# Two-layer trunk of gated FFNs, top-k latent attention and state-space mixer

A Trainium2 kernel in Tile, and a series of changes to it. Each change is traced through the code, then its result is given.

The kernel runs four gated FFNs, an attention stage and a state-space stage over 256 tokens, with a layernorm after each stage. `Weights` streams weight units from DRAM into f4 tiles and splits each into a high and a low float32r part, so that `mm3` forms a product from three matmuls in PSUM. Each FFN first computes `WIDE` pairs of columns for both token halves, then `seven` forms blocks of four columns from seven products, and `out_pieces` adds output rows into the four `accs()` banks, which `tail` completes and `layernorm` reads. Much of an FFN's vector and scalar work, and the transposes of its results, are deferred through `queue`: each `items()` call emits one list, and `later(f, d)` puts `f` d lists ahead. PSUM tags pmm and ptr have two slots each and the acc tags one, so emission order decides which tile gets a bank first.

## The inputs

The reference program's inputs, by name, type and shape:

~~~text
x: float32 [1, 256, 1024]
ln_g: float32 [2, 3, 1024]
ln_b: float32 [2, 3, 1024]
ffn1_w_in: float32 [2, 1024, 5632]
ffn1_w_out: float32 [2, 2816, 1024]
ffn2_w_in: float32 [2, 1024, 5632]
ffn2_w_out: float32 [2, 2816, 1024]
attn_w_in: float32 [1, 1024, 1864]
attn_kv_norm: float32 [1, 256]
attn_w_uk: float32 [1, 16, 64, 256]
attn_w_uv: float32 [1, 16, 256, 64]
attn_w_out: float32 [1, 1024, 1024]
ssm_w_in: float32 [1, 1024, 5152]
ssm_conv_w: float32 [1, 4, 3072]
ssm_conv_b: float32 [1, 3072]
ssm_dt_bias: float32 [1, 32]
ssm_a_log: float32 [1, 32]
ssm_d: float32 [1, 32]
ssm_norm_g: float32 [1, 2048]
ssm_w_out: float32 [1, 2048, 1024]
~~~

## The kernel

This version passes the check below. Parts that the changes do not touch are left out, as marked.

~~~python
from contextlib import ExitStack
import numpy as np
import concourse.bass as bass
import concourse.tile as tile
from concourse import mybir
from concourse._compat import with_exitstack
from concourse.masks import make_identity
F32 = mybir.dt.float32
F32R = mybir.dt.float32r
AF = mybir.ActivationFunctionType
ALU = mybir.AluOpType
AX = mybir.AxisListType
D = 1024
SEQ = 256
DEPTH = 2
DK = D // 128
FF = 2816
NJ = FF // 128
HEADS = 16
HD = 64
KVR = 256
IH = 8
TOPK = 64
INNER = 2048
SH = 32
SG = 4
ALPHA = (2.0 * DEPTH) ** 0.25
LN_EPS = 1e-5
RMS_EPS = 1e-6
MASKED = -1e30
TAKEN = -3e38
OQ, OC, OQI, OKI, OWI = 0, 1024, 1280, 1792, 1856
OZ, OXS, OB, OCC, ODT = 0, 2048, 4096, 4608, 5120
NA_ATTN = KVR + IH + HD
class Plan:
    def __init__(self):
        self.raws, self.forms = [], []
    def raw(self, a):
        self.raws.append(a)
        return len(self.raws) - 1
    def append(self, a):
        self.forms.append((self.raw(a), None, False))
        return self.forms[-1][0]
    def sum(self, r, other, dma=False):
        self.forms.append((r, other, dma))
WIDE = 2
MOST = 2500
def ffn_plan():
    s = [(4, [[0], [1], [2], [3]]), (8, [[6], [7], [4], [5]]), (12, [[10], [11], [8], [9]]),
         (16, [[14], [15], [12], [13]])]
    return [('S', *a) for a in s] + [('R', 20, []), ('R', 21, [])], [16, 17, 18, 19, 20, 21]
def ffn_units(ws, wi, wo, wide):
    def colblk(c0):
        return wi[:, c0:c0 + 128]
    def ktile(blk):
        n = blk.shape[1]
        return blk.reshape(DK, 128, n).transpose(1, 0, 2)
    def out_unit(j):
        ws.append(wo[j * 128:(j + 1) * 128])
    for w in range(wide):
        j = 2 * w
        blk = np.concatenate([wi[:, j * 128:(j + 2) * 128], wi[:, FF + j * 128:FF + (j + 2) * 128]], axis=1)
        t = ktile(blk)
        for k in range(0, DK, 2):
            ws.append(t[:, k:k + 2].reshape(128, -1))
    def quarter(j, kh):
        blk = np.concatenate([wi[:, j * 128:(j + 2) * 128], wi[:, FF + j * 128:FF + (j + 2) * 128]], axis=1)
        t = ktile(blk)
        return [t[:, k:k + 2].reshape(128, -1) for k in (4 * kh, 4 * kh + 2)]
    steps, last = ffn_plan()
    for kind, j, outs in steps:
        if kind == 'S':
            outs = list(outs)
            def out():
                for o in outs.pop(0):
                    out_unit(o)
            b11 = [ws.append(a) for a in quarter(j, 0)]
            b12 = [ws.raw(a) for a in quarter(j + 2, 0)]
            for i in range(2):
                ws.sum(b11[i], b12[i])
            out()
            b22 = [ws.append(a) for a in quarter(j + 2, 1)]
            for i in range(2):
                ws.sum(b11[i], b22[i])
            out()
            for i in range(2):
                ws.sum(b12[i], b22[i], True)
            b21 = [ws.append(a) for a in quarter(j, 1)]
            out()
            for i in range(2):
                ws.sum(b11[i], b21[i], True)
            out()
        else:
            ws.append(ktile(colblk(j * 128)).reshape(128, -1))
            ws.append(ktile(colblk(FF + j * 128)).reshape(128, -1))
            for o in outs:
                out_unit(o)
    for j in last:
        out_unit(j)
def a_units(ws, blk, per):
    t = blk.reshape(DK, 128, -1).transpose(1, 0, 2)
    for k in range(0, DK, per):
        n = min(per, DK - k)
        ws.append(t[:, k:k + n].reshape(128, -1))
def b_units(ws, wi, c0, n):
    for c in range(c0, c0 + n * 128, 128):
        ws.append(wi[:, c:c + 128].reshape(DK, 128, 128).transpose(1, 0, 2).reshape(128, -1))
def attn_units(ws, wi, uk, uv, wo):
    blk = np.concatenate([wi[:, OC:OC + KVR], wi[:, OWI:OWI + IH], wi[:, OKI:OKI + HD]], axis=1)
    a_units(ws, blk, 3)
    a_units(ws, wi[:, OQI:OQI + 512], 2)
    b_units(ws, wi, OQ, 4)
    ukt = uk.transpose(2, 0, 1).reshape(KVR, HEADS * HD)
    uvt = uv.transpose(1, 0, 2).reshape(KVR, HEADS * HD)
    for w in (ukt, uvt):
        for r in range(2):
            ws.append(w[r * 128:(r + 1) * 128])
    b_units(ws, wi, OQ + 512, 4)
    for k in range(8):
        ws.append(wo[k * 128:(k + 1) * 128])
def ssd_units(ws, wi, wo):
    def zcol(g):
        return wi[:, OZ + g * 512:OZ + (g + 1) * 512]
    def out(g, k0, k1):
        for k in range(4 * g + k0, 4 * g + k1):
            ws.append(wo[k * 128:(k + 1) * 128])
    def xs(g, i0, i1):
        b_units(ws, wi, OXS + g * 512 + i0 * 128, i1 - i0)
    blk = np.concatenate([wi[:, ODT:ODT + SH], zcol(0)], axis=1)
    a_units(ws, blk[:, :272], 3)
    a_units(ws, blk[:, 272:], 3)
    a_units(ws, zcol(1), 2)
    b_units(ws, wi, OB, 8)
    xs(0, 0, 4)
    for g in range(2):
        xs(g + 1, 0, 4)
        a_units(ws, zcol(g + 2), 2)
    for i in range(4):
        xs(3, i, i + 1)
        out(0, i, i + 1)
    for g in range(1, SG):
        out(g, 0, 4)
WARM = 3
FILL = 2
def all_units(v):
    ws = Plan()
    ffn_units(ws, v['ffn1_w_in'][0], v['ffn1_w_out'][0], WIDE)
    attn_units(ws, v['attn_w_in'][0], v['attn_w_uk'][0], v['attn_w_uv'][0], v['attn_w_out'][0])
    ffn_units(ws, v['ffn2_w_in'][0], v['ffn2_w_out'][0], WIDE)
    ffn_units(ws, v['ffn1_w_in'][1], v['ffn1_w_out'][1], WIDE)
    ssd_units(ws, v['ssm_w_in'][0], v['ssm_w_out'][0])
    ffn_units(ws, v['ffn2_w_in'][1], v['ffn2_w_out'][1], WIDE)
    return ws
class Weights:
    def __init__(self, nc, raw_tile, split_pool, src, widths, forms, slots, raws):
        self.nc, self.raw_tile, self.sp, self.src = nc, raw_tile, split_pool, src
        self.widths, self.forms, self.slots, self.raws = widths, forms, slots, raws
        self.offs = np.concatenate([[0], np.cumsum(np.array(widths) * 128)]).tolist()
        self.n, self.nraw = len(forms), len(widths)
        self.loaded = self.summed = self.made = self.done = self.dead = self.debt = 0
        self.defer = False
        self.scale = {}
        self.by_dma = set()
        self.raw, self.hl, self.late = {}, {}, []
        self.uses = {}
        self.added, self.prior = set(), {}
        self.adds = [u for u, f in enumerate(forms) if f[2]]
        last = {}
        for u, f in enumerate(forms):
            self.prior[u] = last.get(f[0], (-1, None))
            last[f[0]] = (u, u)
            if f[1] is not None:
                last[f[1]] = (last.get(f[1], (-1, None))[0], u)
            for r in f[:2]:
                if r is not None:
                    self.uses[r] = self.uses.get(r, 0) + 1
    def parts(self, u):
        w = self.widths[self.forms[u][0]]
        return [(0, w // 2), (w // 2, w // 2)] if u == 0 else [(0, w)]
    def load(self):
# ... lines 181 to 183 left out
        for c, n in self.parts(0) if r == 0 else [(0, w)]:
            self.nc.sync.dma_start(t[:, c:c + n], bass.AP(tensor=self.src.tensor, offset=self.offs[r] + c,
                                                          ap=[[w, 128], [1, n]]))
        self.raw[r] = t
        self.loaded += 1
    def used(self, r):
        self.uses[r] -= 1
        if not self.uses[r]:
            self.raw.pop(r)
            self.dead += 1
    def owe(self, cols):
        self.debt += cols
    def product(self):
        self.debt = max(self.debt - 2400, 0)
    def add(self, u):
        r, other, _ = self.forms[u]
        self.nc.gpsimd.dma_start(self.raw[r], self.raw[other], accum_op=ALU.add)
        self.used(other)
        self.added.add(u)
        self.adds.remove(u)
    def early(self):
        for u in self.adds[:8]:
            r, other, _ = self.forms[u]
            form, use = self.prior[u]
            if max(r, other) < self.loaded and max(form, -1) < self.made and form not in self.late \
                    and (use is None or use < self.summed):
                self.add(u)
    def sum(self):
        u = self.summed
        r, other, dma = self.forms[u]
        while self.loaded <= max(r, other or 0):
            self.load()
        if other is not None and u not in self.added:
            held = [i for i, v in enumerate(self.late) if self.forms[v][0] == r]
            if held:
                self.lows(len(self.late) - 1 - held[-1])
            if dma:
                self.add(u)
            else:
                self.nc.vector.tensor_add(self.raw[r], self.raw[r], self.raw[other])
                self.owe(self.widths[r])
                self.used(other)
        self.summed += 1
    def sums(self, ahead=2):
        self.early()
        while self.summed < min(self.n, self.made + ahead):
            u = self.summed
            form = self.prior[u][0]
            if self.forms[u][1] is not None and u not in self.added and (form >= self.made or form in self.late):
                return
            self.sum()
        self.early()
    def make(self, between=None):
# ... lines 237 to 242 left out
        h = self.sp.tile([128, 1024], F32R, name=f"wh{u}", tag="wh", bufs=self.slots)
        lo = self.sp.tile([128, 1024], F32R, name=f"wl{u}", tag="wl", bufs=self.slots)
# ... lines 245 to 263 left out
    def lows(self, keep=0):
        while len(self.late) > max(keep, 0):
            u = self.late.pop(0)
            h, lo = self.hl[u]
            r = self.forms[u][0]
            raw = self.raw[r]
            for c, n in self.parts(u):
                s = slice(c, c + n)
                if u in self.scale:
                    self.nc.vector.scalar_tensor_tensor(lo[:, s], raw[:, s], self.scale[u], h[:, s].bitcast(F32),
                                                        op0=ALU.mult, op1=ALU.subtract)
                else:
                    self.nc.vector.tensor_sub(lo[:, s], raw[:, s], h[:, s].bitcast(F32))
            self.used(r)
        self.prefetch()
    def prefetch(self):
        while self.loaded < self.nraw and self.loaded < self.dead + self.raws:
            self.load()
    def highs(self, n=1):
        while n and self.made < self.n and self.made < self.done + self.slots:
            self.make()
            n -= 1
    def pump(self, n=1, now=False, most=None):
        now = now or not self.defer
        if not now:
            self.lows()
        while n and self.made < self.n and self.made < self.done + self.slots:
            if most is not None and self.debt > most and self.made > self.done + 5:
                break
            self.make()
            n -= 1
        if now:
            self.lows()
        else:
            self.sums()
    def get(self, u):
        while self.made <= u:
            assert self.made < self.done + self.slots, (u, self.done)
            self.make()
        if u in self.late:
            self.lows(len(self.late) - 1 - self.late.index(u))
        return self.hl[u]
    def retire(self, upto):
        for u in [u for u in self.hl if u < upto]:
            self.free(u)
    def free(self, u):
        self.hl.pop(u)
        self.done += 1
def head_banks(n, per, base=0):
    return [[base + b + p + 2 * i for i in range(per)] for b in range(0, n, 2 * per) for p in range(2)]
def bcast_rows(ap, off, n):
    return bass.AP(tensor=ap.tensor, offset=ap.offset + off, ap=[[0, 128], [1, n]])
@with_exitstack
def trunk_kernel(ctx: ExitStack, tc: tile.TileContext, widths, forms, x, ln_g, ln_b, wts, kvg, convp,
                 dt_bias, a_log, d_skip, norm_g, out):
    nc = tc.nc
    SLOTS, RAWS = 10, 4
    consts = ctx.enter_context(tc.tile_pool(name="consts", bufs=1))
    ring = ctx.enter_context(tc.tile_pool(name="ring", bufs=1))
    wk = ctx.enter_context(tc.tile_pool(name="wk", bufs=1))
    dram = ctx.enter_context(tc.tile_pool(name="dram", bufs=1, space=bass.MemoryType.DRAM))
    psum = ctx.enter_context(tc.tile_pool(name="psum", bufs=1, space=bass.MemoryType.PSUM))
    ctx.enter_context(tc.manual_schedule())
    cnt = [0]
    def nm(s):
        cnt[0] += 1
        return f"{s}_{cnt[0]}"
    def f4(s):
        return wk.tile([128, 1024], F32, name=nm(s), tag="f4", bufs=12)
    def f2(s):
        return wk.tile([128, 512], F32, name=nm(s), tag="f2", bufs=9)
    def f1(s):
        return wk.tile([128, 256], F32, name=nm(s), tag="f1", bufs=6)
    def r2(s):
        return wk.tile([128, 512], F32R, name=nm(s), tag="r2", bufs=10)
    def tiny(s, n=32):
        return wk.tile([128, n], F32, name=nm(s), tag=f"tiny{n}", bufs=14 if n == 32 else 4)
    def consts_w(s):
        return wk.tile([128, 64], F32, name=nm(s), tag="sp" + s, bufs=1)
    def pmm():
        return psum.tile([128, 512], F32, name=nm("pmm"), tag="pmm", bufs=2)
    spare = [0]
    def pspare(n):
        spare[0] = (spare[0] + 1) % (n + 2)
        if spare[0] < 2:
            return pmm()
        a, b = divmod(spare[0] - 2, 2)
        return psum.tile([128, 512], F32, name=nm("psp"), tag=f"acc{a}{b}", bufs=1)
    def ptr():
        return psum.tile([128, 512], F32, name=nm("ptr"), tag="ptr", bufs=2)
    W = Weights(nc, f4, ring, wts, widths, forms, SLOTS, RAWS)
    xs_ = [consts.tile([128, D], F32, name=f"x{t}") for t in range(2)]
    def load_x(eng, t, hf):
        c = slice(hf * 512, (hf + 1) * 512)
        eng.dma_start(xs_[t][:, c], x[0, t * 128:(t + 1) * 128, c])
# ... lines 359 to 366 left out
    half = consts.tile([128, 1], F32, name="half")
    nc.vector.memset(half, 0.5)
    nc.scalar.activation(half, half, AF.Silu)
    ident = consts.tile([128, 128], F32, name="ident")
    make_identity(nc, ident)
    warm = ptr()
    def warm_up(n):
        for i in range(n):
            nc.tensor.transpose(warm[:, (i % 4) * 128:(i % 4 + 1) * 128], ident, ident)
    warm_up(10)
    tri = consts.tile([128, 128], F32, name="tri")
# ... lines 378 to 380 left out
    after = consts.tile([128, 128], F32, name="after")
# ... lines 382 to 384 left out
    cbias = consts.tile([128, 128], F32, name="cbias")
# ... lines 386 to 388 left out
    mhalf = consts.tile([128, 1], F32, name="mhalf")
    nc.gpsimd.memset(mhalf, -0.5)
    kvg_sb = consts.tile([128, 2], F32, name="kvg_sb")
    nc.gpsimd.dma_start(kvg_sb, kvg)
    convp_sb = consts.tile([128, 5, 24], F32, name="convp_sb")
    nc.gpsimd.dma_start(convp_sb, convp)
    dtb = consts.tile([128, SH], F32, name="dtb")
    nc.gpsimd.dma_start(dtb, bcast_rows(dt_bias, 0, SH))
    al = consts.tile([128, SH], F32, name="al")
    nc.gpsimd.dma_start(al, bcast_rows(a_log, 0, SH))
    ng_sb = consts.tile([128, 16], F32, name="ng_sb")
    nc.gpsimd.dma_start(ng_sb, norm_g)
    dsk = consts.tile([128, SH], F32, name="dsk")
    nc.gpsimd.dma_start(dsk, bcast_rows(d_skip, 0, SH))
    def rsqrt_pool(src, eps, scale=1.0):
        n = src.shape[1]
        e = tiny("rse")
        nc.gpsimd.tensor_scalar(e[:, :n], src, float(scale), float(eps), op0=ALU.mult, op1=ALU.add)
        o = tiny("rs")
        nc.gpsimd.tensor_tensor(o[:, :n], e[:, :n], mhalf.to_broadcast([128, n]) if n > 1 else mhalf, op=ALU.pow)
        return o[:, :n]
    def split_psum(H, L, ps):
        nc.scalar.copy(H, ps)
        nc.vector.tensor_sub(L, ps, H.bitcast(F32))
    def mm3(ps, lh, ll, rh, rl, first, last, on=False):
        nc.tensor.matmul(ps, lh, rh, start=first, stop=False, skip_group_check=on)
        nc.tensor.matmul(ps, lh, rl, start=False, stop=False, skip_group_check=on)
        nc.tensor.matmul(ps, ll, rh, start=False, stop=last, skip_group_check=on)
    class XT:
        def __init__(self, ff=False):
            self.ff, self.ps, self.forms = ff, {}, {}
            self.HL = wk.tile([128, DK, 2 * SEQ], F32R, name=nm("xT"), tag="xT", bufs=1)
            self.H, self.L = self.HL[:, :, :SEQ], self.HL[:, :, SEQ:]
        def fill(self, t, hfs=(0, 1)):
            for hf in hfs:
                if self.ff:
                    ps = self.ps[t, hf] = psum.tile([128, 512], F32, name=nm("pxT"), tag=f"acc{t}{hf}", bufs=1)
# ... lines 426 to 432 left out
        def sums(self, i):
            if not i:
                self.tmp = f4("xq")
            a, b = self.tmp[:, :512], self.tmp[:, 512:]
            def high(name, o):
                self.forms[name] = [wk.tile([128, 512], F32R, name=nm("xf"), tag="f2", bufs=9) for _ in range(2)]
                nc.scalar.copy(self.forms[name][0], o)
            def low(name, o):
                nc.vector.tensor_sub(self.forms[name][1], o, self.forms[name][0].bitcast(F32))
            if i == 0:
                nc.scalar.copy(b, self.ps[1, 0])
            elif i == 1:
                nc.vector.tensor_sub(a, b, self.ps[1, 1])
                nc.vector.tensor_sub(b, self.ps[0, 0], b)
            elif i == 2:
                high("Q1", a)
                high("S3", b)
            elif i == 3:
                low("Q1", a)
                low("S3", b)
                nc.vector.tensor_sub(a, a, self.ps[0, 0])
            elif i == 4:
                high("S2", a)
            elif i == 5:
                low("S2", a)
                nc.vector.tensor_add(a, a, self.ps[0, 1])
            elif i == 6:
                high("Q4", a)
            else:
                low("Q4", a)
        def side(self, name):
            if name in self.forms:
                H, L = self.forms[name]
# ... lines 466 to 469 left out
    def load_ln(i):
        g, b = f4("lng"), f4("lnb")
        nc.gpsimd.dma_start(g, bcast_rows(ln_g, i * D, D))
        nc.gpsimd.dma_start(b, bcast_rows(ln_b, i * D, D))
        return g, b
    def layernorm(t, acc, c, gb, store=False, rest=None, mid=None, pre=None):
        g, b = gb
        st = tiny("st")
        x_ = xs_[t]
        def add(c0, c1, a):
            nc.vector.scalar_tensor_tensor(x_[:, c0:c1], a, c / ALPHA, x_[:, c0:c1], op0=ALU.mult, op1=ALU.add)
        w = D // 2 if rest is None else D // 4
        n = D // w
        for i in range(n):
            if i * w % 512 == 0:
                add(i * w, i * w + 512, acc[i * w // 512])
            if rest is not None and i == n - 1:
                add(i * w, D, rest)
            if pre and i == n - 1:
                pre()
            nc.vector.bn_stats(st[:, i * 6:i * 6 + 6], x_[:, i * w:(i + 1) * w])
# ... lines 491 to 493 left out
        if mid:
            mid()
        hs = [slice(0, 512), slice(512, D)]
        def center(sl):
            nc.vector.scalar_tensor_tensor(x_[:, sl], x_[:, sl], mv[:, 0:1], g[:, sl],
                                           op0=ALU.subtract, op1=ALU.mult)
        def scale(sl):
            nc.vector.scalar_tensor_tensor(x_[:, sl], x_[:, sl], rstd, b[:, sl], op0=ALU.mult, op1=ALU.add)
            if store:
                nc.sync.dma_start(out[0, t * 128:(t + 1) * 128, sl], x_[:, sl])
        if store:
            for sl in hs:
                center(sl)
            for sl in hs:
                scale(sl)
        else:
            for sl in hs:
                center(sl)
                scale(sl)
    def accs(only=None):
        return {t: [psum.tile([128, 512], F32, name=nm("acc"), tag=f"acc{t}{h}", bufs=1) for h in range(2)]
                for t in range(2) if only in (None, t)}
    def proj_a(ps, xT, t, u0, n, per, retire, k0=0, k1=DK):
        for k in range(k0, k1):
            H, L = W.get(u0 + k // per)
            c = (k % per) * n
            sl = slice(t * 128, (t + 1) * 128)
            mm3(ps, xT.H[:, k, sl], xT.L[:, k, sl], H[:, c:c + n], L[:, c:c + n], k == 0, k == DK - 1)
            if retire and (k % per == per - 1 or k == DK - 1):
                W.retire(u0 + k // per + 1)
    def proj_b(ps, xT, u, retire=True):
        H, L = W.get(u)
        for k in range(DK):
            c = slice(k * 128, (k + 1) * 128)
            mm3(ps, H[:, c], L[:, c], xT.H[:, k, :], xT.L[:, k, :], k == 0, k == DK - 1)
        if retire:
            W.retire(u + 1)
    def proj_w(ps, xT, u):
        H, L = W.get(u)
        for k in range(DK):
            nc.tensor.matmul(ps, H[:, k * 128:(k + 1) * 128], xT.HL[:, k, :], start=k == 0, stop=False)
        for k in range(DK):
            nc.tensor.matmul(ps[:, :SEQ], L[:, k * 128:(k + 1) * 128], xT.H[:, k, :], start=False, stop=k == DK - 1)
        W.retire(u + 1)
    def out_k(acc, t, lh, ll, u, first, last):
        H, L = W.get(u)
        for hf in range(2):
            c = slice(hf * 512, (hf + 1) * 512)
            mm3(acc[t][hf], lh, ll, H[:, c], L[:, c], first, last)
    def tail(acc, c, gb, ks, u, lhs, first, last, hook=None, early=0, ff=False):
        n = len(ks)
        nxt = None
        m = 0 if last else n - 3
        order = [[(i, hf) for a, b in ((0, n - 2), (n - 2, n)) for hf in range(2) for i in range(a, b)],
                 [(i, hf) for i in range(m) for hf in range(2)] + [(i, hf) for hf in range(2) for i in range(m, n)]]
        W.highs(8)
        W.lows()
        for t in range(2):
            for s, (i, hf) in enumerate(order[t]):
                if s == n and not t and hook:
                    hook()
                if s == n + FILL and t and not last:
                    nxt = XT(ff)
                    nxt.fill(0)
                H, L = W.get(u + i)
                if t and hf and last:
                    continue
                cs = slice(hf * 512, (hf + 1) * 512)
                mm3(acc[t][hf], *lhs(ks[i], t), H[:, cs], L[:, cs], first and i == 0, i == n - 1)
                if t and hf:
                    W.free(u + i)
                    if s < 2 * n - 2:
                        W.highs()
                        if s < n + FILL - early:
                            W.lows()
            rest = None
            if t and last:
                rest = pmm()[:, :256]
                for q, ps in enumerate((acc[t][1][:, :256], rest)):
                    ws = slice(512 + q * 256, 768 + q * 256)
                    for i, k in enumerate(ks):
                        H, L = W.get(u + i)
                        mm3(ps, *lhs(k, t), H[:, ws], L[:, ws], q == 1 and i == 0, i == n - 1)
            if t:
                W.lows(len(W.late) - 2)
            layernorm(t, acc[t], c, gb, last, rest, (lambda: W.lows(len(W.late) - 1)) if t and not last else None)
            if not t:
                W.highs(8)
                W.lows()
        return nxt
    def ffn(xT, u0, ln_i, first=False, last=False, ff=False):
# ... lines 585 to 587 left out
        u = u0
        hH, hL = {}, {}
        for w in range(WIDE):
            hH[w], hL[w] = r2("hH"), r2("hL")
        queue = []
        def later(f, d=1):
            while len(queue) < d:
                queue.append([])
            queue[d - 1].append(f)
        def items():
            for f in queue.pop(0) if queue else []:
                f()
        def step(n=2, most=MOST):
            items()
            W.pump(n, most=most)
        ready = {}
        def turn(w, hs):
            pt = psum.tile([128, 512], F32, name=nm("pht"), tag="acc10", bufs=1) if not w else ptr()
            v = pt.rearrange("p (j t) -> p j t", j=2)
            for t in range(2):
                for i in range(2):
                    nc.tensor.transpose(v[:, i, t * 128:(t + 1) * 128], hs[t][:, i * 128:(i + 1) * 128], ident)
            nc.scalar.copy(hH[w], pt)
            return lambda: nc.vector.tensor_sub(hL[w], pt, hH[w].bitcast(F32))
        def glu(t, w, c, sil=None):
            g, h = (c[:, :256], c[:, 256:]) if sil is None else (sil, f1("h"))
            nc.scalar.activation(g, c[:, :256], AF.Silu)
            out_of = sil is not None and (w >= WIDE or (t and w and not first))
            if out_of:
                nc.scalar.copy(h, c[:, 256:])
            def mul():
                nc.vector.tensor_mul(h, h if out_of else c[:, 256:], g)
                W.owe(800)
                ready.setdefault(w, {})[t] = h
                if len(ready[w]) == 2:
                    later(lambda: later(turn(w, ready.pop(w))), 2)
            later(mul)
        def wide(t, w, ps, k0, k1):
            proj_a(ps, xT, t, u + 4 * w, 512, 2, t == 1, k0, k1)
        if first:
            W.make(between=lambda: xT.fill(0, [0]))
            warm_up(WARM)
            xT.fill(1, [0])
            for w in range(WIDE):
                ps = [ptr(), ptr()] if w else [pmm(), pmm()]
                for k in range(0, DK, 2):
                    for t in range(2):
                        if (w, k, t) == (0, 0, 1):
                            W.pump(1, now=True)
                        if (w, k) == (0, 2):
                            xT.fill(t, [1])
                            W.pump(1 + 2 * t, now=True)
                        if (w, k, t) == (0, 4, 1):
                            W.pump(3, now=True)
                        wide(t, w, ps[t], k, k + 2)
                    if w:
                        items()
                        W.pump(1, now=True)
                for t in range(2):
                    glu(t, w, ps[t], f1("sil"))
                if not w:
                    for i in range(8):
                        later(lambda i=i: xT.sums(i), 1 + i // 2)
        else:
            for t in range(2):
                for w in range(WIDE):
                    ps = pmm()
                    if t:
                        for k in range(0, DK, 2):
                            wide(t, w, ps, k, k + 2)
                            if k % 4:
                                W.product()
                            if k + 2 < DK:
                                step(1)
                            W.defer = True
                    else:
                        wide(t, w, ps, 0, 5)
                        items()
                        if w == WIDE - 1:
                            W.lows()
                            xT.fill(1)
                            for i in range(8):
                                later(lambda i=i: xT.sums(i), 1 + i)
                        wide(t, w, ps, 5, DK)
                        items()
                    glu(t, w, ps, f1("sil"))
                    if t:
                        step(1)
        W.defer = True
        u += 4 * WIDE
        acc = {}
        def lhs(j, t):
            s = slice((j % 2) * 256 + t * 128, (j % 2) * 256 + (t + 1) * 128)
            return hH[j // 2][:, s], hL[j // 2][:, s]
        def out_pieces(jjs):
            nonlocal u
            for jj in jjs:
                if not acc:
                    acc.update(accs())
                for t in range(2):
                    out_k(acc, t, *lhs(jj, t), u, jj == 0, False)
                W.product()
                u += 1
                W.retire(u)
                step()
        def product(ps, name, first):
            nonlocal u
            side = xT.side(name)
            for k in range(4):
                H, L = W.get(u + k // 2)
                c = slice((k % 2) * 512, (k % 2 + 1) * 512)
                mm3(ps, *side(k), H[:, c], L[:, c], first and not k, k == 3, not first)
            u += 2
            W.product()
            W.retire(u)
        def one(j):
            nonlocal u
            bank = pmm if j % 2 == 0 else ptr
            if j % 2 == 0:
                hH[j // 2], hL[j // 2] = r2("hH"), r2("hL")
            H, L = [a[j // 2][:, (j % 2) * 256:(j % 2 + 1) * 256] for a in (hH, hL)]
            g, h = f1("gate"), f1("h")
            def half(o):
                nonlocal u
                ps = bank()
                proj_w(ps, xT, u)
                W.product()
                u += 1
                nc.scalar.copy(o, ps[:, SEQ:])
                return lambda: nc.vector.tensor_add(o, ps[:, :SEQ], o)
            def mul():
                nc.vector.tensor_mul(h, h, g)
                W.owe(1400)
                later(lambda: nc.scalar.copy(H, h))
                later(lambda: nc.vector.tensor_sub(L, h, H.bitcast(F32)), 2)
            later(half(g))
            step(most=None)
            later(lambda: nc.scalar.activation(g, g, AF.Silu))
            later(half(h))
            later(mul, 2)
            step(most=None)
        def seven(j, outs):
            outs = list(outs)
            def out():
                out_pieces(outs.pop(0))
            w = j // 2
            for i in (w, w + 1):
                hH[i], hL[i] = r2("hH"), r2("hL")
            X, Y, Z = pmm(), pmm(), None
            c1, c2 = f4("c1"), f4("c2")
            p1, u2, u3, y5 = c1[:, :512], c1[:, 512:], c2[:, :512], c2[:, 512:]
            def c12():
                nc.vector.tensor_sub(u2, Y, u2)
                W.owe(600)
                later(lambda: glu(0, w + 1, u2))
            def c22():
                nc.vector.tensor_sub(y5, y5, u3)
                W.owe(600)
                later(lambda: glu(1, w + 1, y5))
            def c11():
                nc.vector.tensor_add(p1, Z, p1)
                W.owe(600)
                later(lambda: glu(0, w, p1))
            product(X, "A11", True)
            product(Y, "Q1", True)
            nc.scalar.copy(p1, X)
            nc.scalar.copy(y5, Y)
            step(4)
            out()
            product(Y, "Q4", False)
            step()
            product(X, "S2", False)
            nc.scalar.copy(u2, X)
            later(c12)
            step()
            out()
            product(X, "S3", False)
            nc.scalar.copy(u3, X)
            later(c22)
            step()
            Z = ptr()
            product(Z, "A12", True)
            later(c11)
            step()
            out()
            product(X, "A22", False)
            glu(1, w, X, f1("sil"))
            step()
            out()
        steps, ks = ffn_plan()
        for kind, j, outs in steps:
            W.raws = 9 if j < 18 else 7
            if kind == 'S':
                seven(j, outs)
            else:
                one(j)
                out_pieces(outs)
        while queue:
            items()
        gb = load_ln(ln_i)
        return u + len(ks), tail(acc, 0.5, gb, ks, u, lhs, False, last, ff=ff)
    def attention(xT, u, ln_i):
        kiT = f1("kiT")
        cT = [r2("cT") for _ in range(2)]
        qiT = f4("qiT")
        lt, ki, qs, ss = {}, {}, {}, {}
        uq = u + 3
        def latent(t):
            ps = pmm()
            proj_a(ps[:, :NA_ATTN], xT, t, u, NA_ATTN, 3, t == 1)
            lt[t] = f2("lt")
            nc.scalar.copy(lt[t][:, :NA_ATTN], ps[:, :NA_ATTN])
            sq = f1("sq")
            ss[t] = tiny("ss")
            nc.scalar.activation(sq, lt[t][:, :KVR], AF.Square, accum_out=ss[t][:, 0:1])
        def latent_norm(t):
            rc = rsqrt_pool(ss[t][:, 0:1], RMS_EPS, 1.0 / KVR)
            ki[t] = f1("ki")
            nc.vector.tensor_copy(ki[t][:, :128].rearrange("p (a d) -> p a d", a=2),
                                  lt[t][:, KVR + IH:NA_ATTN][:, None, :].to_broadcast([128, 2, HD]))
            wi = lt[t][:, KVR:KVR + IH]
            nc.vector.tensor_scalar(wi, wi, IH ** -0.5, None, op0=ALU.mult)
            nc.vector.tensor_scalar(lt[t][:, :KVR], lt[t][:, :KVR], rc, None, op0=ALU.mult)
        def qi_wide(t, k0, k1, ps):
            proj_a(ps, xT, t, uq, 512, 2, t == 1, k0, k1)
            if k1 == DK:
                qs[t] = f2("qs")
                nc.scalar.copy(qs[t], ps)
        def latent_tr(t):
            ts_ = slice(t * 128, (t + 1) * 128)
            pt = ptr()
            for i in range(2):
                nc.tensor.transpose(pt[:, i * 128:(i + 1) * 128], lt[t][:, i * 128:(i + 1) * 128], ident)
            nc.tensor.transpose(pt[:, 256:384], ki[t][:, :128], ident)
            cf = f1("cf")
            for i in range(2):
# ... lines 824 to 827 left out
            cfv = cf.rearrange("p (r s) -> p r s", r=2)
            nc.scalar.copy(cv[0], cfv)
            nc.vector.tensor_sub(cv[1], cfv, cv[0].bitcast(F32))
        def qi_tr(t):
            pt = ptr()
            for i in range(4):
                nc.tensor.transpose(pt[:, i * 128:(i + 1) * 128], qs[t][:, i * 128:(i + 1) * 128], ident)
            nc.scalar.copy(qiT.rearrange("p (k t) -> p k t", k=4)[:, :, t * 128:(t + 1) * 128],
                           pt.rearrange("p (k t) -> p k t", k=4))
        latent(0)
# ... lines 838 to 844 left out
        W.raws = 4
        W.defer = True
        W.pump(3)
        ps = pmm()
        qi_wide(1, 0, 4, ps)
# ... lines 850 to 912 left out
        def k_pair(m2):
            ps = pspare(2)
            for i in range(2):
                m = 2 * m2 + i
                for r in range(2):
                    H, L = W.get(uk + r)
# ... lines 919 to 922 left out
        def v_half(t, hf):
            ps = pspare(2)
            c = slice(hf * 512, (hf + 1) * 512)
            for r in range(2):
                H, L = W.get(uv + r)
# ... lines 928 to 933 left out
        def pair_heads(t, hf, b):
            return head_banks(8, 512 // (128 * (t + 1)), 8 * hf)[2 * b:2 * b + 2]
        def logits(t, hf, b, now=True):
            hss = pair_heads(t, hf, b)
            nk, per = 128 * (t + 1), len(hss[0])
# ... lines 939 to 958 left out
            return lambda: [exps(t, hss[q], lg[q], mx) for q in range(2)]
        def exps(t, hs, lg, mx):
            nk = 128 * (t + 1)
            for i, h in enumerate(hs):
                c = slice(i * nk, (i + 1) * nk)
                nc.scalar.activation(lg[:, c], lg[:, c], AF.Exp, bias=mx[:, h:h + 1], scale=-1.0,
                                     accum_out=sums[t][:, h:h + 1])
# ... lines 966 to 984 left out
        def pv(t, hf, b):
            hss = pair_heads(t, hf, b)
            if not b:
                po[t, hf] = psum.tile([128, 512], F32, name=nm("po"), tag=f"acc1{hf}", bufs=1)
# ... lines 989 to 997 left out
        def o_split(t, hf):
            oT[t, hf] = (r2("oH"), r2("oL"))
            split_psum(*oT[t, hf], po[t, hf])
        def lhs(k, t):
            s = slice((k % 4) * 128, (k % 4 + 1) * 128)
            H, L = oT[t, k // 4]
            return H[:, s], L[:, s]
        def out_part(k, hf, t):
            if not acc:
                acc.update(accs(0))
            H, L = W.get(uo + k)
            cs = slice(hf * 512, (hf + 1) * 512)
            mm3(acc[t][hf], *lhs(k, t), H[:, cs], L[:, cs], k == 0, k == 7)
        def out_both(k, t):
            for hf in range(2):
                out_part(k, hf, t)
# ... lines 1014 to 1090 left out
        acc[1] = [psum.tile([128, 512], F32, name=nm("acc"), tag="acc10", bufs=1)]
# ... lines 1092 to 1097 left out
        acc[1].append(psum.tile([128, 512], F32, name=nm("acc"), tag="acc11", bufs=1))
# ... lines 1099 to 1116 left out
    def ssd(xT, u, ln_i):
# ... lines 1118 to 1121 left out
        scr = dram.tile([2, SH, 128], F32, name="scr")
# ... lines 1123 to 1185 left out
        def xbank():
            turn[0] += 1
            return psum.tile([128, 512], F32, name=nm("pxs"), tag=("acc00", "acc01", "acc10")[turn[0] % 3], bufs=1)
        def z_half(g, t, i, uu):
# ... lines 1190 to 1192 left out
            for k in range(4 * i, 4 * i + 4):
                H, L = W.get(uu + k // 2)
# ... lines 1195 to 1204 left out
        def decay_load(t, g):
            M[t, g] = f4("M")
            nc.gpsimd.dma_start(M[t, g], scr[t:t + 1, g * 8:(g + 1) * 8, :].rearrange("o h l -> o (h l)")
                                .to_broadcast([128, 1024]))
        bT, cTt = f4("bT"), f4("cTt")
        late = []
        def flush():
            while late:
                nc.scalar.activation(*late.pop(0), AF.Silu)
# ... lines 1214 to 1247 left out
        def hv(ap):
            return ap.rearrange("p (h d) -> p h d", h=8)
        def hb(ap, g):
            return ap[:, g * 8:(g + 1) * 8][:, :, None].to_broadcast([128, 8, 64])
# ... lines 1252 to 1260 left out
        def decay_exp(t, g, on_act=False):
            nc.scalar.activation(M[t, g], M[t, g], AF.Exp, scale=-1.0 if on_act else 1.0)
        def decay_cb(t, g):
            mv = M[t, g].rearrange("p (h l) -> p h l", h=8)
            nc.vector.tensor_mul(mv, mv, cbm[:, None, t * 512 + g * 128:t * 512 + (g + 1) * 128]
                                 .to_broadcast([128, 8, 128]))
        yT = {}
        y, xd, xe, ss = {}, {}, {}, {}
        def x_tok(t, g):
            if t:
                pt = ptr()
            elif g < 3:
                pt = psum.tile([128, 512], F32, name=nm("pxt"), tag="acc11", bufs=1)
# ... lines 1274 to 1280 left out
        def x_end(g):
            xe[g] = f2("xe")
            nc.vector.tensor_mul(hv(xe[g]), hv(y[0]), hb(dend, g))
# ... lines 1284 to 1290 left out
        def carry(g):
            po = ptr()
            nc.tensor.matmul(po, cross[:, g * 128:(g + 1) * 128], xe[g], start=True, stop=True)
            nc.vector.tensor_mul(hv(xe[g]), hv(po), hb(eacs, g))
            nc.vector.tensor_add(xd[1], xd[1], xe[g])
        def gate(t, g, py):
            nc.vector.tensor_add(y[t], py, xd[t])
            nc.vector.tensor_mul(y[t], y[t], zs[g][:, t * 512:(t + 1) * 512])
        def square(t):
            ss[t] = tiny("ss")
            nc.scalar.activation(xd[t], y[t], AF.Square, accum_out=ss[t][:, 0:1])
        def root(t):
            ss[t] = rsqrt_pool(ss[t][:, 0:1], RMS_EPS, 1.0 / 512)
        def norm(t):
            nc.scalar.activation(y[t], y[t], AF.Copy, scale=ss[t])
        def y_tr(t, g):
            pt = ptr()
            for i in range(4):
                nc.tensor.transpose(pt[:, i * 128:(i + 1) * 128], y[t][:, i * 128:(i + 1) * 128], ident)
            yT[g, t] = (r2("yH"), r2("yL"))
            split_psum(*yT[g, t], pt)
        def xs_tile(g, i, uu):
# ... lines 1313 to 1317 left out
            o = wk.tile([128, 256], F32, name=nm("xsT"), tag="xsT", bufs=5)
# ... lines 1319 to 1321 left out
        def out_piece(k, uu):
            if not acc:
                acc.update(accs())
            for t in range(2):
                H, L = yT[k // 4, t]
# ... lines 1327 to 1427 left out
        def late_y():
            y_tr(1, 3)
        def lhs(k, t):
            H, L = yT[k // 4, t]
            s = slice(k % 4 * 128, (k % 4 + 1) * 128)
            return H[:, s], L[:, s]
# ... lines 1434 to 1443 left out
_ARGS = ['x', 'ln_g', 'ln_b', 'wts', 'kvg', 'convp', 'dt_bias', 'a_log', 'd_skip', 'norm_g']
def kernel(**inputs):
# ... lines 1446 to 1462 left out
    for name in _ARGS:
        a = np.ascontiguousarray(host[name])
        arrays[f"in_{name}_dram"] = a
        args.append(nc.dram_tensor(f"in_{name}_dram", a.shape, _mybir.dt.from_np(a.dtype),
                                   kind="ExternalInput").ap())
    args.append(nc.dram_tensor("out_0_dram", (1, SEQ, D), _mybir.dt.from_np(np.dtype('float32')),
# ... lines 1469 to 1474 left out
~~~

## The check

Each version is built for the chip and then run in the instruction-level simulator with its race detector on. The run must end, and the outputs must be finite and agree with the reference within bounds. A version can fail by a data race (a PSUM bank conflict among them), a semaphore race, a deadlock, NaN or inf, wrong values, a read of memory that it has not written, or a refusal by the build. The simulator fills memory that was never written with NaN and refuses most reads of bytes that still belong to an earlier tile. Tile gives a tile its slot at its first write; tiles of one tag take their slots in the order in which the code first writes them, while other ready work may be reordered; a deadlock over slots is found when the kernel is built.

## Change 1, to the kernel above

This one passes the check and is taken as given; later changes start from it.

~~~diff
--- before.py
+++ after.py
@@ -44,12 +44,16 @@
     def sum(self, r, other, dma=False):
         self.forms.append((r, other, dma))
 WIDE = 2
+LAG = 6
+SEVEN = (4, 8, 12, 16)
 MOST = 2500
-def ffn_plan():
-    s = [(4, [[0], [1], [2], [3]]), (8, [[6], [7], [4], [5]]), (12, [[10], [11], [8], [9]]),
-         (16, [[14], [15], [12], [13]])]
-    return [('S', *a) for a in s] + [('R', 20, []), ('R', 21, [])], [16, 17, 18, 19, 20, 21]
-def ffn_units(ws, wi, wo, wide):
+def ffn_steps():
+    steps = []
+    for j in SEVEN:
+        steps.append(('S', j, [[j - 2], [j - 1], [j - 4], [j - 3]] if j > SEVEN[0] else [[], [0], [1], [2, 3]]))
+    steps += [('R', j, []) for j in range(SEVEN[-1] + 4, NJ)]
+    return steps
+def ffn_units(ws, wi, wo, wide, lag):
     def colblk(c0):
         return wi[:, c0:c0 + 128]
     def ktile(blk):
@@ -67,8 +71,7 @@
         blk = np.concatenate([wi[:, j * 128:(j + 2) * 128], wi[:, FF + j * 128:FF + (j + 2) * 128]], axis=1)
         t = ktile(blk)
         return [t[:, k:k + 2].reshape(128, -1) for k in (4 * kh, 4 * kh + 2)]
-    steps, last = ffn_plan()
-    for kind, j, outs in steps:
+    for kind, j, outs in ffn_steps():
         if kind == 'S':
             outs = list(outs)
             def out():
@@ -95,7 +98,7 @@
             ws.append(ktile(colblk(FF + j * 128)).reshape(128, -1))
             for o in outs:
                 out_unit(o)
-    for j in last:
+    for j in range(NJ - lag, NJ):
         out_unit(j)
 def a_units(ws, blk, per):
     t = blk.reshape(DK, 128, -1).transpose(1, 0, 2)
@@ -144,12 +147,12 @@
 FILL = 2
 def all_units(v):
     ws = Plan()
-    ffn_units(ws, v['ffn1_w_in'][0], v['ffn1_w_out'][0], WIDE)
+    ffn_units(ws, v['ffn1_w_in'][0], v['ffn1_w_out'][0], WIDE, LAG)
     attn_units(ws, v['attn_w_in'][0], v['attn_w_uk'][0], v['attn_w_uv'][0], v['attn_w_out'][0])
-    ffn_units(ws, v['ffn2_w_in'][0], v['ffn2_w_out'][0], WIDE)
-    ffn_units(ws, v['ffn1_w_in'][1], v['ffn1_w_out'][1], WIDE)
+    ffn_units(ws, v['ffn2_w_in'][0], v['ffn2_w_out'][0], WIDE, LAG)
+    ffn_units(ws, v['ffn1_w_in'][1], v['ffn1_w_out'][1], WIDE, LAG)
     ssd_units(ws, v['ssm_w_in'][0], v['ssm_w_out'][0])
-    ffn_units(ws, v['ffn2_w_in'][1], v['ffn2_w_out'][1], WIDE)
+    ffn_units(ws, v['ffn2_w_in'][1], v['ffn2_w_out'][1], WIDE, LAG)
     return ws
 class Weights:
     def __init__(self, nc, raw_tile, split_pool, src, widths, forms, slots, raws):
@@ -544,7 +547,7 @@
         n = len(ks)
         nxt = None
         m = 0 if last else n - 3
-        order = [[(i, hf) for a, b in ((0, n - 2), (n - 2, n)) for hf in range(2) for i in range(a, b)],
+        order = [[(i, hf) for hf in range(2) for i in range(n)],
                  [(i, hf) for i in range(m) for hf in range(2)] + [(i, hf) for hf in range(2) for i in range(m, n)]]
         W.highs(8)
         W.lows()
@@ -597,30 +600,27 @@
         def items():
             for f in queue.pop(0) if queue else []:
                 f()
-        def step(n=2, most=MOST):
+        def step(n=2):
             items()
-            W.pump(n, most=most)
-        ready = {}
-        def turn(w, hs):
-            pt = psum.tile([128, 512], F32, name=nm("pht"), tag="acc10", bufs=1) if not w else ptr()
-            v = pt.rearrange("p (j t) -> p j t", j=2)
-            for t in range(2):
-                for i in range(2):
-                    nc.tensor.transpose(v[:, i, t * 128:(t + 1) * 128], hs[t][:, i * 128:(i + 1) * 128], ident)
-            nc.scalar.copy(hH[w], pt)
-            return lambda: nc.vector.tensor_sub(hL[w], pt, hH[w].bitcast(F32))
+            W.pump(n, most=MOST)
+        def tr(t, w, h):
+            pt = psum.tile([128, 512], F32, name=nm("pht"), tag=f"acc1{t}", bufs=1) if w < WIDE - t else ptr()
+            for i in range(2):
+                nc.tensor.transpose(pt[:, i * 128:(i + 1) * 128], h[:, i * 128:(i + 1) * 128], ident)
+            v = pt[:, :256].rearrange("p (j t) -> p j t", j=2)
+            sl = (slice(None), slice(None), slice(t * 128, (t + 1) * 128))
+            H, L = [a[w].rearrange("p (j t) -> p j t", j=2)[sl] for a in (hH, hL)]
+            nc.scalar.copy(H, v)
+            return lambda: nc.vector.tensor_sub(L, v, H.bitcast(F32))
         def glu(t, w, c, sil=None):
             g, h = (c[:, :256], c[:, 256:]) if sil is None else (sil, f1("h"))
             nc.scalar.activation(g, c[:, :256], AF.Silu)
-            out_of = sil is not None and (w >= WIDE or (t and w and not first))
-            if out_of:
+            if sil is not None and w >= WIDE:
                 nc.scalar.copy(h, c[:, 256:])
             def mul():
-                nc.vector.tensor_mul(h, h if out_of else c[:, 256:], g)
+                nc.vector.tensor_mul(h, h if w >= WIDE else c[:, 256:], g)
                 W.owe(800)
-                ready.setdefault(w, {})[t] = h
-                if len(ready[w]) == 2:
-                    later(lambda: later(turn(w, ready.pop(w))), 2)
+                later(lambda: later(tr(t, w, h)), 2 if first or w >= WIDE else 4 - t * w)
             later(mul)
         def wide(t, w, ps, k0, k1):
             proj_a(ps, xT, t, u + 4 * w, 512, 2, t == 1, k0, k1)
@@ -721,11 +721,11 @@
                 later(lambda: nc.scalar.copy(H, h))
                 later(lambda: nc.vector.tensor_sub(L, h, H.bitcast(F32)), 2)
             later(half(g))
-            step(most=None)
+            step()
             later(lambda: nc.scalar.activation(g, g, AF.Silu))
             later(half(h))
             later(mul, 2)
-            step(most=None)
+            step()
         def seven(j, outs):
             outs = list(outs)
             def out():
@@ -774,8 +774,7 @@
             glu(1, w, X, f1("sil"))
             step()
             out()
-        steps, ks = ffn_plan()
-        for kind, j, outs in steps:
+        for kind, j, outs in ffn_steps():
             W.raws = 9 if j < 18 else 7
             if kind == 'S':
                 seven(j, outs)
@@ -785,7 +784,7 @@
         while queue:
             items()
         gb = load_ln(ln_i)
-        return u + len(ks), tail(acc, 0.5, gb, ks, u, lhs, False, last, ff=ff)
+        return u + LAG, tail(acc, 0.5, gb, list(range(NJ - LAG, NJ)), u, lhs, False, last, ff=ff)
     def attention(xT, u, ln_i):
         kiT = f1("kiT")
         cT = [r2("cT") for _ in range(2)]
~~~

## Change 2, on top of change 1

~~~diff
--- before.py
+++ after.py
@@ -50,7 +50,7 @@
 def ffn_steps():
     steps = []
     for j in SEVEN:
-        steps.append(('S', j, [[j - 2], [j - 1], [j - 4], [j - 3]] if j > SEVEN[0] else [[], [0], [1], [2, 3]]))
+        steps.append(('S', j, [j - 2, j - 1, j - 4, j - 3] if j > SEVEN[0] else list(range(j))))
     steps += [('R', j, []) for j in range(SEVEN[-1] + 4, NJ)]
     return steps
 def ffn_units(ws, wi, wo, wide, lag):
@@ -73,9 +73,10 @@
         return [t[:, k:k + 2].reshape(128, -1) for k in (4 * kh, 4 * kh + 2)]
     for kind, j, outs in ffn_steps():
         if kind == 'S':
-            outs = list(outs)
+            outs = outs + [None] * (4 - len(outs))
             def out():
-                for o in outs.pop(0):
+                o = outs.pop(0)
+                if o is not None:
                     out_unit(o)
             b11 = [ws.append(a) for a in quarter(j, 0)]
             b12 = [ws.raw(a) for a in quarter(j + 2, 0)]
@@ -727,9 +728,11 @@
             later(mul, 2)
             step()
         def seven(j, outs):
-            outs = list(outs)
+            outs = outs + [None] * (4 - len(outs))
             def out():
-                out_pieces(outs.pop(0))
+                o = outs.pop(0)
+                if o is not None:
+                    out_pieces([o])
             w = j // 2
             for i in (w, w + 1):
                 hH[i], hL[i] = r2("hH"), r2("hL")
~~~

The change flattens the out lists to single pieces padded with None, and gives the first seven the pieces 0 to 3, one per out() call. Two things are to be checked: whether ffn_units appends units in the order in which seven consumes them, and whether every tr tile in acc10 or acc11 is first written before accs() takes those tags.

`ffn_units` appends two b11 units, two sums, a piece, two b22, two sums, a piece, two sums, two b21, a piece, two sums, a piece. `seven` runs A11, Q1, `out()`, Q4, S2, `out()`, S3, A12, `out()`, A22, `out()`; each product takes two units and each piece one. Both pop the same list, so the orders agree.

In the first FFN the `mul`s of w = 1 run in `step(4)` of `seven(4)` and queue their `tr` with delay 2. The first `out()` pops 0: `accs()` is called, `out_k` first writes `acc[1][0]` in acc10, and the piece's step pops an empty list. Only the step after Q4 runs `tr` for t = 0, w = 1. As `w < WIDE - t` holds, its pht tile asks for acc10.

That tag has one slot, held by `acc[1][0]` until `layernorm` reads it in `tail`. The matmuls that complete it are issued behind this transpose, and the Trainium skill's TensorE page states that matmuls run in program order. The transpose waits for a slot whose release waits for the transpose.

Verdict: it deadlocks.

Result: the version deadlocked.

~~~text
DeadlockException: Deadlock detected!
Tile pht_66_492 (needed by I-493, InstMatmult from kernel.py::610) is waiting for a slot of tag 'acc10' of pool 'psum' (bufs=1); all of that tag's slots are held by acc_62_450.
Tile raw_71_532 (needed by I-533, InstDMACopy from kernel.py::189) is waiting for a slot of tag 'f4' of pool 'wk' (bufs=12); all of that tag's slots are held by c1_56_398, c2_57_399, raw_19_178, raw_21_197, raw_24_226, raw_58_428, raw_59_430, raw_64_468, raw_65_470, raw_68_502, raw_69_504, raw_70_530.
If the tiles on a line above must be live at the same time, raise bufs= for their tag or give some of them another tag.
  line 1472, in kernel: with _tile.TileContext(nc) as tc:
~~~

## Change 3, on top of change 1

~~~diff
--- before.py
+++ after.py
@@ -46,14 +46,19 @@
 WIDE = 2
 LAG = 6
 SEVEN = (4, 8, 12, 16)
+SEVEN_FIRST = (8, 12, 16)
 MOST = 2500
-def ffn_steps():
-    steps = []
-    for j in SEVEN:
-        steps.append(('S', j, [[j - 2], [j - 1], [j - 4], [j - 3]] if j > SEVEN[0] else [[], [0], [1], [2, 3]]))
-    steps += [('R', j, []) for j in range(SEVEN[-1] + 4, NJ)]
+def ffn_steps(first):
+    steps, j, o = [], 2 * WIDE, 0
+    while j < NJ:
+        kind, n = ('S', 4) if j in (SEVEN_FIRST if first else SEVEN) else ('R', 1)
+        j += n
+        outs = list(range(o, min(o + 4, max(o, j - LAG))))
+        o += len(outs)
+        steps.append((kind, j - n, outs))
+    assert o == NJ - LAG, o
     return steps
-def ffn_units(ws, wi, wo, wide, lag):
+def ffn_units(ws, wi, wo, wide, lag, first=False):
     def colblk(c0):
         return wi[:, c0:c0 + 128]
     def ktile(blk):
@@ -71,11 +76,12 @@
         blk = np.concatenate([wi[:, j * 128:(j + 2) * 128], wi[:, FF + j * 128:FF + (j + 2) * 128]], axis=1)
         t = ktile(blk)
         return [t[:, k:k + 2].reshape(128, -1) for k in (4 * kh, 4 * kh + 2)]
-    for kind, j, outs in ffn_steps():
+    for kind, j, outs in ffn_steps(first):
         if kind == 'S':
-            outs = list(outs)
+            outs = outs + [None] * (4 - len(outs))
             def out():
-                for o in outs.pop(0):
+                o = outs.pop(0)
+                if o is not None:
                     out_unit(o)
             b11 = [ws.append(a) for a in quarter(j, 0)]
             b12 = [ws.raw(a) for a in quarter(j + 2, 0)]
@@ -147,7 +153,7 @@
 FILL = 2
 def all_units(v):
     ws = Plan()
-    ffn_units(ws, v['ffn1_w_in'][0], v['ffn1_w_out'][0], WIDE, LAG)
+    ffn_units(ws, v['ffn1_w_in'][0], v['ffn1_w_out'][0], WIDE, LAG, True)
     attn_units(ws, v['attn_w_in'][0], v['attn_w_uk'][0], v['attn_w_uv'][0], v['attn_w_out'][0])
     ffn_units(ws, v['ffn2_w_in'][0], v['ffn2_w_out'][0], WIDE, LAG)
     ffn_units(ws, v['ffn1_w_in'][1], v['ffn1_w_out'][1], WIDE, LAG)
@@ -604,7 +610,7 @@
             items()
             W.pump(n, most=MOST)
         def tr(t, w, h):
-            pt = psum.tile([128, 512], F32, name=nm("pht"), tag=f"acc1{t}", bufs=1) if w < WIDE - t else ptr()
+            pt = psum.tile([128, 512], F32, name=nm("pht"), tag=f"acc1{t}", bufs=1) if w < WIDE else ptr()
             for i in range(2):
                 nc.tensor.transpose(pt[:, i * 128:(i + 1) * 128], h[:, i * 128:(i + 1) * 128], ident)
             v = pt[:, :256].rearrange("p (j t) -> p j t", j=2)
@@ -615,12 +621,10 @@
         def glu(t, w, c, sil=None):
             g, h = (c[:, :256], c[:, 256:]) if sil is None else (sil, f1("h"))
             nc.scalar.activation(g, c[:, :256], AF.Silu)
-            if sil is not None and w >= WIDE:
-                nc.scalar.copy(h, c[:, 256:])
             def mul():
-                nc.vector.tensor_mul(h, h if w >= WIDE else c[:, 256:], g)
+                nc.vector.tensor_mul(h, c[:, 256:], g)
                 W.owe(800)
-                later(lambda: later(tr(t, w, h)), 2 if first or w >= WIDE else 4 - t * w)
+                later(lambda: later(tr(t, w, h)), 4 if w < WIDE and not first else 2)
             later(mul)
         def wide(t, w, ps, k0, k1):
             proj_a(ps, xT, t, u + 4 * w, 512, 2, t == 1, k0, k1)
@@ -647,7 +651,7 @@
                     glu(t, w, ps[t], f1("sil"))
                 if not w:
                     for i in range(8):
-                        later(lambda i=i: xT.sums(i), 1 + i // 2)
+                        later(lambda i=i: xT.sums(i), 1 + i)
         else:
             for t in range(2):
                 for w in range(WIDE):
@@ -727,9 +731,13 @@
             later(mul, 2)
             step()
         def seven(j, outs):
-            outs = list(outs)
+            outs = outs + [None] * (4 - len(outs))
             def out():
-                out_pieces(outs.pop(0))
+                o = outs.pop(0)
+                if o is not None:
+                    out_pieces([o])
+                else:
+                    step()
             w = j // 2
             for i in (w, w + 1):
                 hH[i], hL[i] = r2("hH"), r2("hL")
@@ -774,7 +782,7 @@
             glu(1, w, X, f1("sil"))
             step()
             out()
-        for kind, j, outs in ffn_steps():
+        for kind, j, outs in ffn_steps(first):
             W.raws = 9 if j < 18 else 7
             if kind == 'S':
                 seven(j, outs)
~~~

The change generates ffn_steps by a loop with a separate plan for the first FFN, moves all wide tr tiles to acc10 and acc11 with new delays, and drops the glu copy. Two things are to be checked: whether tensor_mul reads c[:, 256:] before its PSUM slot is reused, and whether every pht tile precedes the accs() tile of its tag in each FFN.

pmm has two slots. In the later FFNs the `mul`s of (t, w) = (0, 0) and (0, 1) are emitted in the `items()` inside (0, 1) and the first step of (1, 0). Those of (1, 0) and (1, 1) come in the step after their own `glu`. In `seven`, `glu(1, w, X, f1("sil"))` is X's last user, and the next `step()` emits its `mul`. Every read precedes the bank's next tile.

In the first FFN the w = 1 pht tiles are written in the first step of `one(5)`, and piece 0 follows `one(6)`. In a later FFN, `seven(4)` gets `range(0, min(4, max(0, 8 - 6)))`, pieces 0 and 1. The `mul` of (1, 1) runs in the wide loop's last step with delay 4: `step(4)`, piece 0's step, the step after Q4, then `tr` in the step after S2.

Piece 0 has by then written `acc[1][1]` into acc11, one slot. `tr` with `w < WIDE` wants acc11 too. That slot is freed by `layernorm` in `tail`, after matmuls queued behind this transpose on TensorE. Neither can proceed.

Verdict: it deadlocks.

Result: the version deadlocked.

~~~text
DeadlockException: Deadlock detected!
Tile pht_456_3387 (needed by I-3388, InstMatmult from kernel.py::615) is waiting for a slot of tag 'acc11' of pool 'psum' (bufs=1); all of that tag's slots are held by acc_452_3327.
Tile raw_460_3422 (needed by I-3423, InstDMACopy from kernel.py::194) is waiting for a slot of tag 'f4' of pool 'wk' (bufs=12); all of that tag's slots are held by c1_444_3275, c2_445_3276, raw_385_2924, raw_394_2992, raw_447_3307, raw_448_3309, raw_453_3344, raw_454_3346, raw_455_3366, raw_457_3394, raw_458_3396, raw_459_3420.
If the tiles on a line above must be live at the same time, raise bufs= for their tag or give some of them another tag.
  line 1477, in kernel: with _tile.TileContext(nc) as tc:
~~~

## Change 4, on top of change 1

~~~diff
--- before.py
+++ after.py
@@ -50,7 +50,7 @@
 def ffn_steps():
     steps = []
     for j in SEVEN:
-        steps.append(('S', j, [[j - 2], [j - 1], [j - 4], [j - 3]] if j > SEVEN[0] else [[], [0], [1], [2, 3]]))
+        steps.append(('S', j, [[j - 2], [j - 1], [j - 4], [j - 3]] if j > SEVEN[0] else [[0], [1], [2], [3]]))
     steps += [('R', j, []) for j in range(SEVEN[-1] + 4, NJ)]
     return steps
 def ffn_units(ws, wi, wo, wide, lag):
@@ -604,7 +604,7 @@
             items()
             W.pump(n, most=MOST)
         def tr(t, w, h):
-            pt = psum.tile([128, 512], F32, name=nm("pht"), tag=f"acc1{t}", bufs=1) if w < WIDE - t else ptr()
+            pt = psum.tile([128, 512], F32, name=nm("pht"), tag=f"acc1{t}", bufs=1) if w < WIDE - (t or first) else ptr()
             for i in range(2):
                 nc.tensor.transpose(pt[:, i * 128:(i + 1) * 128], h[:, i * 128:(i + 1) * 128], ident)
             v = pt[:, :256].rearrange("p (j t) -> p j t", j=2)
@@ -620,7 +620,7 @@
             def mul():
                 nc.vector.tensor_mul(h, h if w >= WIDE else c[:, 256:], g)
                 W.owe(800)
-                later(lambda: later(tr(t, w, h)), 2 if first or w >= WIDE else 4 - t * w)
+                later(lambda: later(tr(t, w, h)), 2 if first or t or w >= WIDE else 4)
             later(mul)
         def wide(t, w, ps, k0, k1):
             proj_a(ps, xT, t, u + 4 * w, 512, 2, t == 1, k0, k1)
~~~

The change starts out pieces at the first out() of the first seven, sends w = 1 transposes of the first FFN to ptr, and shortens the tr delay for t = 1. Two things are to be checked: whether every pht tile in acc10 or acc11 is written and released before accs() tiles need those slots, and whether the ptr slots free up in order for tr and Z.

In the first FFN `WIDE - (t or first)` is 1, so only w = 0 uses acc10 and acc11: `tr` in the third `items()` of the w = 1 loop, the freeing `tensor_sub` in the fourth. In the others, t = 0 uses acc10, with `tr` in the third step of (t, w) = (1, 0) and the first of (1, 1). Tile (1, 0) uses acc11, written in the second step of (1, 1) and freed in the third. All precede the first `out()` of `seven(4)`, where `accs()` is called.

In the first FFN the ptr pair of the w = 1 products is last read by the `mul`s in `step(4)`. Both w = 1 `tr` tiles take the two slots in the step after Q4, and the step after S2 emits their `tensor_sub`s. Z is first written after S3 and its next step, so a slot is free; c11 reads it in the step after A12, before `tr` of (0, 3). In the others (1, 1) is the one tile of w < WIDE in ptr, written in piece 0's step and freed after Q4. In `step(4)` of `seven(8)`, `tr` (1, 2) waits for the slot of (1, 3); the `tensor_sub` that frees it writes `hL[3]`, which that of (0, 3) has already written, so it waits for no later tile.

Verdict: it passes the check.

Result: the version passed the check.

## Change 5, on top of change 1

~~~diff
--- before.py
+++ after.py
@@ -46,14 +46,20 @@
 WIDE = 2
 LAG = 6
 SEVEN = (4, 8, 12, 16)
+SEVEN_FIRST = (8, 12, 16)
 MOST = 2500
-def ffn_steps():
-    steps = []
-    for j in SEVEN:
-        steps.append(('S', j, [[j - 2], [j - 1], [j - 4], [j - 3]] if j > SEVEN[0] else [[], [0], [1], [2, 3]]))
-    steps += [('R', j, []) for j in range(SEVEN[-1] + 4, NJ)]
+def ffn_steps(first):
+    steps, j, o = [], 2 * WIDE, 0
+    while j < NJ:
+        kind, n = ('S', 4) if j in (SEVEN_FIRST if first else SEVEN) else ('R', 1)
+        j += n
+        most = 0 if not first and j <= 8 else 4 if kind == 'S' or first else 2
+        outs = list(range(o, min(o + most, max(o, j - LAG))))
+        o += len(outs)
+        steps.append((kind, j - n, outs))
+    assert o == NJ - LAG, o
     return steps
-def ffn_units(ws, wi, wo, wide, lag):
+def ffn_units(ws, wi, wo, wide, lag, first=False):
     def colblk(c0):
         return wi[:, c0:c0 + 128]
     def ktile(blk):
@@ -71,11 +77,12 @@
         blk = np.concatenate([wi[:, j * 128:(j + 2) * 128], wi[:, FF + j * 128:FF + (j + 2) * 128]], axis=1)
         t = ktile(blk)
         return [t[:, k:k + 2].reshape(128, -1) for k in (4 * kh, 4 * kh + 2)]
-    for kind, j, outs in ffn_steps():
+    for kind, j, outs in ffn_steps(first):
         if kind == 'S':
-            outs = list(outs)
+            outs = outs + [None] * (4 - len(outs))
             def out():
-                for o in outs.pop(0):
+                o = outs.pop(0)
+                if o is not None:
                     out_unit(o)
             b11 = [ws.append(a) for a in quarter(j, 0)]
             b12 = [ws.raw(a) for a in quarter(j + 2, 0)]
@@ -147,7 +154,7 @@
 FILL = 2
 def all_units(v):
     ws = Plan()
-    ffn_units(ws, v['ffn1_w_in'][0], v['ffn1_w_out'][0], WIDE, LAG)
+    ffn_units(ws, v['ffn1_w_in'][0], v['ffn1_w_out'][0], WIDE, LAG, True)
     attn_units(ws, v['attn_w_in'][0], v['attn_w_uk'][0], v['attn_w_uv'][0], v['attn_w_out'][0])
     ffn_units(ws, v['ffn2_w_in'][0], v['ffn2_w_out'][0], WIDE, LAG)
     ffn_units(ws, v['ffn1_w_in'][1], v['ffn1_w_out'][1], WIDE, LAG)
@@ -604,7 +611,7 @@
             items()
             W.pump(n, most=MOST)
         def tr(t, w, h):
-            pt = psum.tile([128, 512], F32, name=nm("pht"), tag=f"acc1{t}", bufs=1) if w < WIDE - t else ptr()
+            pt = psum.tile([128, 512], F32, name=nm("pht"), tag=f"acc1{t}", bufs=1) if w < WIDE else ptr()
             for i in range(2):
                 nc.tensor.transpose(pt[:, i * 128:(i + 1) * 128], h[:, i * 128:(i + 1) * 128], ident)
             v = pt[:, :256].rearrange("p (j t) -> p j t", j=2)
@@ -615,12 +622,10 @@
         def glu(t, w, c, sil=None):
             g, h = (c[:, :256], c[:, 256:]) if sil is None else (sil, f1("h"))
             nc.scalar.activation(g, c[:, :256], AF.Silu)
-            if sil is not None and w >= WIDE:
-                nc.scalar.copy(h, c[:, 256:])
             def mul():
-                nc.vector.tensor_mul(h, h if w >= WIDE else c[:, 256:], g)
+                nc.vector.tensor_mul(h, c[:, 256:], g)
                 W.owe(800)
-                later(lambda: later(tr(t, w, h)), 2 if first or w >= WIDE else 4 - t * w)
+                later(lambda: later(tr(t, w, h)), 4 if w < WIDE and not first else 2)
             later(mul)
         def wide(t, w, ps, k0, k1):
             proj_a(ps, xT, t, u + 4 * w, 512, 2, t == 1, k0, k1)
@@ -647,7 +652,7 @@
                     glu(t, w, ps[t], f1("sil"))
                 if not w:
                     for i in range(8):
-                        later(lambda i=i: xT.sums(i), 1 + i // 2)
+                        later(lambda i=i: xT.sums(i), 1 + i)
         else:
             for t in range(2):
                 for w in range(WIDE):
@@ -727,9 +732,11 @@
             later(mul, 2)
             step()
         def seven(j, outs):
-            outs = list(outs)
+            outs = outs + [None] * (4 - len(outs))
             def out():
-                out_pieces(outs.pop(0))
+                o = outs.pop(0)
+                if o is not None:
+                    out_pieces([o])
             w = j // 2
             for i in (w, w + 1):
                 hH[i], hL[i] = r2("hH"), r2("hL")
@@ -774,7 +781,7 @@
             glu(1, w, X, f1("sil"))
             step()
             out()
-        for kind, j, outs in ffn_steps():
+        for kind, j, outs in ffn_steps(first):
             W.raws = 9 if j < 18 else 7
             if kind == 'S':
                 seven(j, outs)
~~~

The change generates ffn_steps by a loop with per-step limits and a separate first-FFN plan, moves wide tr tiles to acc10 and acc11, and drops the glu copy. Two things are to be checked: whether every pht tile is written and released before accs() needs its tag in each FFN, and whether tensor_mul reads c[:, 256:] before its PSUM slot is reused.

The first FFN writes its last pht tiles in the first step of `one(5)`, and `accs()` follows `one(6)`. Elsewhere `seven(4)` has no pieces: `tr` of (t, w) = (1, 1) runs in the step after S3, its `tensor_sub` in the next, and `accs()` waits for `seven(8)`. X's `mul` is emitted in the step after its `glu`, before the next pmm tile. Both places hold.

The empty `out()` calls make no step, so `seven(4)` has six. Its last leaves `tr` (0, 3) for the next list and `tr` (1, 3), `tr` (1, 2) for the one after. `step(4)` of `seven(8)` runs the first, whose `tensor_sub` joins the second list's end. Piece 0's step thus emits `tr` (1, 3), `tr` (1, 2), then that `tensor_sub`.

Tiles (0, 3) and (1, 3) hold both ptr slots, so (1, 2) waits. Freeing (0, 3) needs its `tensor_sub`, the first write of `hL[3]`, tag r2. In code order r2's earlier first write is `hH[2]`, by the copy of (1, 2), which needs the waiting transposes. Tile (1, 3) is freed by a still later `tensor_sub` into `hL[3]`. The circle closes.

Verdict: it deadlocks.

Result: the version deadlocked.

~~~text
DeadlockException: Deadlock detected!
Tile ptr_475_3543 (needed by I-3544, InstMatmult from kernel.py::616) is waiting for a slot of tag 'ptr' of pool 'psum' (bufs=2); all of that tag's slots are held by ptr_467_3499, ptr_474_3539.
Tile raw_476_3552 (needed by I-3553, InstDMACopy from kernel.py::195) is waiting for a slot of tag 'f4' of pool 'wk' (bufs=12); all of that tag's slots are held by c1_444_3276, c1_465_3471, c2_466_3472, raw_446_3306, raw_447_3308, raw_448_3310, raw_449_3340, raw_452_3370, raw_454_3399, raw_455_3401, raw_468_3506, raw_469_3508.
If the tiles on a line above must be live at the same time, raise bufs= for their tag or give some of them another tag.
  line 1476, in kernel: with _tile.TileContext(nc) as tc:
~~~
